# A change to a kernel

A Trainium2 kernel in Tile for eight cores. Each change is traced through the code before it is run; then its result is given, and at the end why.

## The inputs

From the reference program:

~~~python
D_MODEL = 1024
BATCH = 1
SEQ = 256
DEPTH = 2
N_MIXERS = 2
N_POOL_LAYERS = (DEPTH + 1) // 2
N_MOBA_LAYERS = DEPTH // 2
POOL_WINDOWS = (2, 4, 8, 16)
N_POOL_GROUPS = len(POOL_WINDOWS)
POOL_GROUP = D_MODEL // N_POOL_GROUPS
HEAD_DIM = 64
N_HEADS = D_MODEL // HEAD_DIM
MOBA_BLOCK = 256
MOBA_TOPK = 3
Q_CHUNK = 128
NUM_BUCKETS = 32
MAX_DISTANCE = 1024
D_FF = 4 * D_MODEL
EPS = 1e-6
DEPTH_2 = 1
D_CONV = 1024
CONV_K = 31
D_RNN = 1280
LRU_HEADS = 16
LRU_BLOCK = D_RNN // LRU_HEADS
LRU_CONV_K = 4
LRU_C = 8.0
D_FF_2 = ((int(math.ceil(8 * D_MODEL / 3)) + 255) // 256) * 256
IN_SPLITS = (2 * D_CONV, D_RNN, D_RNN, D_MODEL, D_MODEL)
D_IN = sum(IN_SPLITS)
_drawn_inputs = setup_float32
def setup_float32(seed=0):
    out = dict(first_inputs(seed))
    for name, value in second_inputs(seed + 1).items():
        if name != "x":
            out[name + "_2"] = value
    return out
def setup_float32(seed=0):
    import zlib
    import numpy as np
    out = dict(_drawn_inputs(seed))
    spreads = {}
    factors = {'norm_mix': 7.384,
     'norm_mlp': 3.835,
     'pool_scale': 3.608,
     'norm1_g_2': 4.959,
     'b_in_2': 3.388,
     'conv_dw_b_2': 12.495,
     'conv_ln_g_2': 142.965,
     'conv_ln_b_2': 132.477,
     'conv_b_out_2': 92.867,
     'lru_conv_b_2': 12.586,
     'lru_ba_2': 55.546,
     'lru_bx_2': 46.045,
     'norm2_g_2': 17.816,
     'norm_f_g_2': 23.239}
    for name, (base, spread) in spreads.items():
        noise = np.random.default_rng([zlib.crc32(name.encode()), seed]).standard_normal(out[name].shape)
        drawn = base * np.exp(spread * noise) if base else spread * noise
        out[name] = __import__('jax').numpy.asarray(drawn.astype(out[name].dtype))
    for name, factor in factors.items():
        out[name] = (out[name] * factor).astype(out[name].dtype)
    return out
def setup_inputs():
    return {k: jnp.asarray(v).astype(jnp.bfloat16) for k, v in setup_float32(0).items()}
~~~

## The kernel

This version passes the check below. Parts that the changes do not touch are left out, as marked.

~~~python
import math
import numpy as np
import ml_dtypes
import concourse.bass as bass
from concourse import mybir
A = mybir.AluOpType
AF = mybir.ActivationFunctionType
AX = mybir.AxisListType
BF = mybir.dt.bfloat16
F32 = mybir.dt.float32
FH = mybir.dt.float16
G8 = [list(range(8))]
ALL = ("core_a", "core_b", "hbm")
EPS = 1e-6
# ... lines 15 to 73 left out
def kernel(tc, ins, outs):
    nc = tc.nc
    V, S, T, P = nc.vector, nc.scalar, nc.tensor, nc.gpsimd
    out = outs[0]
    from contextlib import ExitStack
    with ExitStack() as es:
        wp = es.enter_context(tc.tile_pool(name="w", bufs=1))
        ap = es.enter_context(tc.tile_pool(name="a", bufs=1))
        psp = es.enter_context(tc.tile_pool(name="ps", bufs=1, space=bass.MemoryType.PSUM))
        es.enter_context(tc.manual_schedule(engines={mybir.EngineType.PE, mybir.EngineType.Activation, mybir.EngineType.SP, mybir.EngineType.DVE, mybir.EngineType.Pool}))
        pid = nc.partition_id()
        def wt(name, shape, dt=BF, tag=None):
            return wp.tile(shape, dt, name=name, tag=tag or name, bufs=1)
        def at(name, shape, dt=BF, tag=None, bufs=1):
            if tag is None:
                return ap.tile(shape, dt, name=name)
            return ap.tile(shape, dt, name=name, tag=tag, bufs=bufs)
        def mmps(name, shape=None, dt=F32):
            return psp.tile(shape or [128, 512], dt, name=name, tag="mm", bufs=4)
        def accps(name, shape=None, dt=F32):
            return psp.tile(shape or [128, 256], dt, name=name, tag="acc", bufs=2)
        def stps(name, shape=None, dt=F32):
            return psp.tile(shape or [128, 256], dt, name=name, tag="st", bufs=2)
        gate = [None]
        def ld(o, i, eng=None):
            if not isinstance(i, bass.AP):
                i = i[:]
            d = (eng or nc.sync).dma_start(out=o, in_=i)
            if eng is None and gate[0] is not None:
                tc.add_manual_dep(d.ins, gate[0].ins.name, mybir.DependencyInfo(mybir.DependencyClass.Sync, mybir.DependencyReason.DATA), reason="load after")
                gate[0] = None
            return d
        cst_d = nc.inline_tensor(_bf(_cst()), name="cst_c")
        oneh_d = nc.inline_tensor(_bf(_onehot()), name="oneh_c")
        seld = nc.inline_tensor(np.tile(np.where(np.arange(16) % 2 == 0, EPS, 1.0).astype(np.float32)[:, None], (1, 128)), name="sel_c")
        stA = at("stA", [32, 128])
        stB = at("stB", [64, 128])
        stC = at("stC", [32, 80])
        where = {}
        fill = {id(stA): 0, id(stB): 0, id(stC): 0}
        def vec(st, name, src, n, eng=None):
            p0 = fill[id(st)]
            where[name] = (st, p0)
            ld(st[p0:p0 + n, :], src, eng)
            fill[id(st)] = p0 + n
# ... lines 119 to 124 left out
        fill[id(st0)] = fill[id(stS)] = fill[id(stL)] = 0
# ... lines 126 to 128 left out
        vec(st0, "c", ins["c"][0].rearrange("(f p) -> f p", p=128), 8)
        ld(x_sb[:], xr[:, :, bass.ds((pid // 2) * 256, 256)], nc.scalar)
        ld(cst[:], cst_d[bass.ds(pid // 2, 1)].rearrange("g p n -> p (g n)"))
        vec(st0, "cown", ins["c"][:, bass.ds(pid * 128, 128)], 1, nc.scalar)
        V.memset(wz[:], 0.0)
        V.memset(stA[:], 0.0)
        V.memset(stB[:], 0.0)
        V.memset(stC[:], 0.0)
        wmA = wt("wmA", [128, 3, 1024], tag="s13")
        ld(wmA[:, 0:2, :], ins["w_mod"][0, bass.ds(pid * 128, 128), 2048:4096].rearrange("p (j n) -> p j n", j=2))
        ld(wmA[:, 2, :], ins["w_mod"][0, bass.ds(pid * 128, 128), 4096:5120])
        dact = at("dact", [1, 1], F32)
        S.activation(out=dact[:], in_=wz[0:1, 0:1], func=AF.Exp)
        wpool = wt("wpool", [128, 2, 128])
        ld(wpool[:], ins["w_pool"][0, 0].rearrange("(k p) n -> p k n", p=128))
        wm0 = ins["w_mod"][0]
        wsc1 = wt("wsc1", [128, 8, 256], tag="s4")
        ld(wsc1[:], wm0.rearrange("(k p) n -> p k n", p=128)[:, :, bass.ds(1024 + (pid // 2) * 256, 256)])
        vec(stS, "bsc1g", ins["b_mod"][0, bass.ds(1024 + (pid // 2) * 256, 256)].rearrange("(f p) -> f p", p=128), 2, nc.scalar)
# ... lines 148 to 159 stand in the diff
        V.memset(ones_b[:], 1.0)
        ones8 = at("ones8", [8, 128], F32)
        V.memset(ones8[:], 1.0)
        epsc = at("epsc", [128, 1], F32)
# ... lines 164 to 166 left out
        GAT = "R p f -> S p R f"
        A2A = "R p S f -> S p R f"
        ROW = "R p f -> S (R p) f"
        class Block:
# ... lines 171 to 175 left out
            def send(self, key, src, kind, pat):
                d, sem = self.dst[key], self.cc.sems[self.at[key]]
                n = self.cc.remote_dma_broadcast_einops(d[:], src[:], remote_sem=sem, **{kind: pat})
                self.cc.wait_inc(sem, n, acquire=[d[:]])
                self.left -= 1
                if self.left == 0:
                    self.cm.__exit__(None, None, None)
        def u_tiles(nm, f16, n=1):
            out = {}
            for h in range(2):
                w = 130 if (h == 0 and f16) else 128
                out[f"U{h}"] = at(f"U{nm}{h}", [128, 8, w], FH if f16 else BF, tag=f"U{h}", bufs=2)
                out[f"R{h}"] = at(f"R{nm}{h}", [8 * n, 128], F32, tag=f"R{n}{h}", bufs=2)
            return out
        def h_tiles(nm, dt=FH, tag="rcv"):
            return {f"{tag}{h}": at(f"{tag}{nm}{h}", [128, 8, 128], dt, tag=f"{tag}{h}") for h in range(2)}
        blk = [None]
        def open_block(**dst):
            blk[0] = Block(**dst)
        open_block(ssq=at("SSQ", [128, 8, 2], F32), modA=at("mrA", [128, 8, 3], F32), **u_tiles("m0", True))
        nw_ = [0]
        def warm(n, w=512):
            if n <= 0:
                return
            nw_[0] += 1
            d = mmps(f"dum{nw_[0]}")
            for _ in range(n):
                T.matmul(d[:, 0:w], wz[:, 0:128], wz[:, 0:w], start=True, stop=True)
        vt_ = {}
        def turn(st, n, w):
            ps = stps(f"vps{len(vt_)}", [w, n], BF)
            T.transpose(ps[:], st[:], ident[0:n, 0:n])
            v = at(f"vecs{len(vt_)}", [w, n], F32)
            V.tensor_copy(out=v[:], in_=ps[:])
            vt_[id(st)] = v
        def vv(name, i=0, n=1):
            st, p0 = where[name]
            return vt_[id(st)][:, p0 + i:p0 + i + n]
        v8 = vv
        def modpart(nm, w, nj):
            ps = stps(f"mp{nm}", [128, 8 * nj])
            for s in range(8):
                for j in range(nj):
                    c = s * nj + j
                    T.matmul(ps[:, c:c + 1], w[:, j, s * 128:(s + 1) * 128], cact[:, 8:9], start=True, stop=True)
            snd = at(f"ms{nm}", [128, 8, nj], F32)
            g = V.tensor_copy(out=snd[:], in_=ps[:].rearrange("p (s j) -> p s j", s=8))
            return (blk[0].dst["mod" + nm[0]], snd), g
        def modsum(nm, rcv, b, nj):
            m = at(f"mo{nm}", [128, nj], F32)
            V.tensor_reduce(out=m[:], in_=rcv[:].rearrange("p r j -> p j r"), op=A.add, axis=AX.X)
            V.tensor_tensor(out=m[:], in0=m[:], in1=b, op=A.add)
            return m
        def scale_of(nm, sc, g):
            m = at(nm, [128, 1], F32)
            V.scalar_tensor_tensor(out=m[:], in0=sc, scalar=1.0, in1=g, op0=A.add, op1=A.mult)
            return m[:]
        wu, wd = [], []
        def load_up(l, c, k):
            if c == 0 and k == 0:
                wu.append(wt(f"wu{l}", [128, 8, 512]))
            cs, ks = slice(c * 256, c * 256 + 256), slice(k * 4, k * 4 + 4)
            return ld(wu[l][:, ks, cs], ins["w_up"][l].rearrange("(k p) n -> p k n", p=128)[:, ks, cs])
        def load_down(l, k, n=2):
            if k == 0:
                wd.append(wt(f"wd{l}", [128, 4, 1024]))
            return ld(wd[l][:, k:k + n, :], ins["w_down"][l].rearrange("(k p) n -> p k n", p=128)[:, k:k + n, :])
        warm(3)
# ... lines 244 to 246 left out
        V.tensor_copy(out=xo[:], in_=x_sb[:, :, bass.ds((pid % 2) * 128, 128)])
        for h in range(2):
            V.scalar_tensor_tensor(out=junk[:, h, :], in0=xo[:, h, :], scalar=1.0, in1=xo[:, h, :], op0=A.mult, op1=A.mult, accum_out=ssq[:, h:h + 1])
        blk[0].send("ssq", ssq, "repeat", GAT)
        P.memset(relb[32:33, :], -1e30)
        vec(stA, "bmod", ins["b_mod"][:].rearrange("l (j d) -> (l j) d", j=6)[:, bass.ds(pid * 128, 128)], 12, nc.gpsimd)
        vec(stA, "pscale", ins["pool_scale"], 1, nc.gpsimd)
        vec(stA, "nmlp", ins["norm_mlp"], 2, nc.gpsimd)
        vec(stA, "nmix", ins["norm_mix"][:, bass.ds(pid * 128, 128)], 2, nc.gpsimd)
        ld(relb[0:32, :], ins["rel_bias"], nc.gpsimd)
        ld(oneh[:], oneh_d[:], nc.gpsimd)
        vec(stL, "lam", ins["lru_lambda_2"][0].rearrange("(h p) -> h p", p=80), 2, nc.gpsimd)
        turn(st0, 9, 128)
        warm(4)
        ce = at("ce", [128, 9], F32)
        S.activation(out=ce[:], in_=vv("c", 0, 9), func=AF.Exp, scale=-1.0)
        V.tensor_scalar(out=ce[:], in0=ce[:], scalar1=1.0, scalar2=None, op0=A.add)
        V.reciprocal(out=ce[:], in_=ce[:])
        cact = at("cact", [128, 9], FH)
        V.tensor_tensor(out=cact[:], in0=ce[:], in1=vv("c", 0, 9), op=A.mult)
        S.activation(out=dact[:], in_=epsc[0:1, :], func=AF.Abs_reciprocal_sqrt)
        r0 = at("r0", [128, 2], F32)
        V.tensor_reduce(out=r0[:], in_=blk[0].dst["ssq"][:].rearrange("p r j -> p j r"), op=A.add, axis=AX.X)
        S.activation(out=r0[:], in_=r0[:], func=AF.Abs_reciprocal_sqrt, scale=1.0 / 1024, bias=epsc[:])
        turn(stS, 4, 128)
        xs = at("xs", [128, 2, 256], FH)
        for h in range(2):
            V.tensor_scalar(out=xs[:, h, :], in0=x_sb[:, h, :], scalar1=r0[:, h:h + 1], scalar2=None, op0=A.mult)
        pl = at("pl", [128, 2, 256], FH)
        plp = [mmps(f"pl{f}", [128, 256]) for f in range(2)]
# ... lines 277 to 279 left out
        V.tensor_copy(out=pl[:, 0, :], in_=plp[0][:])
        S.copy(out=pl[:, 1, :], in_=plp[1][:])
        x0ps = mmps("x0ps", [128, 256], BF)
# ... lines 283 to 285 left out
        S.copy(out=x0[:], in_=x0ps[:])
        load_up(0, 0, 0)
        load_up(0, 0, 1)
        vec(stB, "nfin", ins["norm_final"][:].unsqueeze(0), 1)
# ... lines 290 to 307 stand in the diff
        idh = at("idh", [128, 128], FH)
        V.tensor_copy(out=idh[:], in_=ident[:])
        identf = at("identf", [128, 128], F32)
        V.tensor_copy(out=identf[:], in_=ident[:])
        mps = stps("mps", [128, 2])
        for f in range(2):
            for k in range(8):
                T.matmul(mps[:, f:f + 1], wsc1[:, k, f * 128:(f + 1) * 128], cact[:, k:k + 1], start=(k == 0), stop=(k == 7))
        sc1g = at("sc1g", [128, 2], F32)
# ... lines 317 to 329 stand in the diff
                S.copy(out=eb[:], in_=ps[:])
                ebs.append(eb)
        def toeplitz_out():
            for h in range(2):
                scr = nc.dram_tensor(f"toep{h}", [128 * 513], BF)
                ld(scr[:].rearrange("(p w) -> p w", w=513)[:, 0:384], ebs[h][:])
                scrs.append(scr)
        def toeplitz_in():
            for h in range(2):
                tv = scrs[h][128:128 + 127 * 512 + 512].rearrange("(p w) -> p w", w=512)
# ... lines 340 to 346 stand in the diff
        yps = accps("yps")
        for k in range(2):
            T.matmul(yps[:], wps[:, k, :], pl[:, k, :], start=(k == 0), stop=(k == 1))
        nml64 = at("nml64", [128, 4], F32)
        V.tensor_scalar(out=nml64[:, 0:2], in0=vv("nmlp", 0, 2), scalar1=1.0 / 64, scalar2=None, op0=A.mult)
        V.tensor_scalar(out=nml64[:, 2:3], in0=vv("nmix", 1), scalar1=1.0 / 64, scalar2=None, op0=A.mult)
        class Sender:
            def __init__(self, nm, f16, sh=None, stat=None, n=1):
                self.nm, self.f16, self.sh, self.n = nm, f16, sh, n
                self.stat = ones_b if stat is None else stat
                self.U, self.R, self.u, self.sq = [None] * 2, [None] * 2, [None] * 2, [None] * 2
            def put(self, h, src, scale=None, ufrom=None, kept=None):
                nm = f"{self.nm}{h}"
                w = 130 if (h == 0 and self.f16) else 128
                u = at(f"u{nm}", [128, w], FH if self.f16 else BF, tag=f"u{h}", bufs=2)
# ... lines 362 to 364 left out
                if ufrom is not None:
                    src = ufrom(u, h)
                else:
                    self.du = V.tensor_scalar(out=u[:, 0:128], in0=src, scalar1=scale, scalar2=None, op0=A.mult)
                sq = at(f"sq{nm}", [128, 128], tag=f"sq{h}", bufs=2)
                S.activation(out=sq[:], in_=src, func=AF.Square)
                if kept is not None:
                    kept(h)
                self.u[h], self.sq[h] = u, sq
            def go(self, h, gated=None):
                nm, n = f"{self.nm}{h}", self.n
                ps = stps(f"sps{nm}", [n, 128])
                T.matmul(ps[:], self.stat[:], self.sq[h][:], start=True, stop=True)
                st = at(f"st{nm}", [n, 128], F32, tag=f"strow{n}{h}", bufs=2)
                g = V.tensor_copy(out=st[:], in_=ps[:])
                if gated is not None:
                    gate[0] = g
                    gated()
                blk[0].send(f"U{h}", self.u[h], "repeat", GAT)
                blk[0].send(f"R{h}", st, "repeat", ROW)
                self.U[h], self.R[h] = blk[0].dst[f"U{h}"], blk[0].dst[f"R{h}"]
            def rstat(self, h):
                nm = f"{self.nm}{h}"
                ps = stps(f"rps{nm}", [128, 128])
                T.matmul(ps[:], ones8[:], self.R[h][:], start=True, stop=True)
                r = at(f"r{nm}", [128, 128], F32, tag=f"rr{h}", bufs=2)
                k2 = 4096.0 if self.f16 else 1.0
                S.activation(out=r[:], in_=ps[:], func=AF.Abs_reciprocal_sqrt, scale=1.0 / 1024 / k2, bias=(epsk if self.f16 else epsc)[:])
                return r
        def keep(nm, h, ps):
            xn = at(f"x{nm}{h}", [128, 128], F32, tag=f"xk{h}", bufs=2)
            V.tensor_copy(out=xn[:], in_=ps)
            return xn
        def bc(r, n, p=128):
            return r[0:p, :].unsqueeze(1).to_broadcast([p, n, 128])
# ... lines 400 to 459 stand in the diff
            V.tensor_scalar(out=dg[:], in0=id64[:], scalar1=g[:], scalar2=None, op0=A.mult)
            for h in range(2):
                for k in range(8):
                    T.matmul(acc[h][:], dg[:], rcv[h][:, k, :], start=False, stop=(k == 7))
                yield h, acc[h]
        modA = modsum("A", itA[0], vv("bmod", 2, 3), 3)
        g1p = at("g1p", [128, 1], F32)
        V.tensor_tensor(out=g1p[:], in0=modA[:, 0:1], in1=vv("pscale"), op=A.mult)
        scm0 = scale_of("scm0", modA[:, 2:3], nml64[:, 0:1])
        sd = Sender("m0", True, modA[:, 1:2])
        x1 = []
        for h in range(2):
            xn = at(f"x1{h}", [128, 128], F32, tag=f"xk{h}", bufs=2)
            V.scalar_tensor_tensor(out=xn[:], in0=yps[:, hs(h)], scalar=g1p[:], in1=x0[:, hs(h)], op0=A.mult, op1=A.add)
            x1.append(xn)
            sd.put(h, xn[:], scm0)
            if h == 1:
                gate[0] = sd.du
            else:
                gate[0] = sd.du
# ... lines 480 to 486 stand in the diff
        spm = at("spm", [80, 2], F32)
        wqkv = wt("wqkv", [128, 8, 3, 128])
        wmB = wt("wmB", [128, 5, 1024], tag="s12")
        wmG = wt("wmG", [128, 2, 1024])
# ... lines 491 to 505 stand in the diff
        def partB():
            blk[0].send("modG", modpart("G0", wmG[:, 0:1, :], 1)[0][1], "rearrange", A2A)
            mB["it"], _ = modpart("B", wmB, 2)
# ... lines 509 to 514 stand in the diff
                load_qkv(2)
                toeplitz_in()
        wo = wt("wo", [128, 8, 128])
        def loads2():
            ld(wmB[:, 2:5, :], ins["w_mod"][1, bass.ds(pid * 128, 128), 2048:5120].rearrange("p (j n) -> p j n", j=3))
            ld(wo[:], ins["w_o"][0].rearrange("(k p) n -> p k n", p=128))
            load_up(1, 0, 1)
        vtz = at("vtz", [128, 2, 384], FH)
        qz = [at(f"qz{h}", [128, 2, 128], FH) for h in range(2)]
        def fill0():
            V.memset(vtz[:], 0.0)
            for h in range(2):
                V.memset(qz[h][:], 0.0)
            V.tensor_scalar(out=spa[:], in0=v8("lam", 0, 2), scalar1=-1.0, scalar2=None, op0=A.mult)
            V.tensor_tensor(out=spa[:], in0=spa[:], in1=v8("lam", 0, 2), op=A.max)
        x2 = [None, None]
        for h, ps in mlp("m0", sd, x1, vv("bmod", 5), 0, partB, gated=loads1, after=after0, fill=fill0, late=late0):
            if h == 0:
                modB = modsum("B", mB["it"][0], vv("bmod", 6, 2), 2)
                scat = scale_of("scat", modB[:, 1:2], nml64[:, 2:3])
                sd = Sender("at", True, modB[:, 0:1])
            def kept(h, ps=ps):
                x2[h] = keep("2", h, ps[:])
            sd.put(h, ps[:], scat, kept=kept)
# ... lines 539 to 544 stand in the diff
        def cd_make(eng, k0, k1):
            for k in range(k0, k1):
                eng.tensor_scalar(out=cd[:, k, :], in0=ident[:], scalar1=vv("cdw", k), scalar2=None, op0=A.mult)
        bq = at("bq", [128, 3], F32)
        qk = []
        vps_ = []
        rr = []
        q_, k_, v_ = [], [], []
        sps = []
        pe = [at("peA", [128, 2, 128], FH), at("peB", [128, 2, 256], FH)]
        nmx = [at(f"nmx{h}", [128, 2], F32) for h in range(2)]
        sm = [at(f"sm{h}", [128, 2], F32) for h in range(2)]
        def qkmm(h, mid=None):
            w = 128 if h else 130
            ps = mmps(f"qk{h}", [128, 2, w])
            for t in range(2):
                for k in range(8):
                    T.matmul(ps[:, t, :], wqkv[:, k, t, :], sd.U[h][:, k, :], start=(k == 0), stop=(k == 7))
                if t == 0 and h == 0:
                    sd.go(1, loads2)
                    open_block(**h_tiles("", FH, "O"), modC=at("mrC", [128, 8, 3], F32), **u_tiles("m1", True))
                    cd_make(P, 0, 8)
                if t == 0 and mid is not None:
                    mid()
            return ps
        def qkev(h, ps, r):
            if h == 0:
                V.tensor_scalar(out=bq[:, 0:1], in0=ps[:, 0, 128:129], scalar1=0.125, scalar2=None, op0=A.mult)
            tt = at(f"tq{h}", [128, 128], F32, tag="tv", bufs=2)
            V.tensor_tensor(out=tt[:], in0=ps[:, 0, 0:128], in1=r[:], op=A.mult)
            kk = at(f"k{h}", [128, 128], FH)
            V.tensor_tensor(out=kk[:], in0=ps[:, 1, 0:128], in1=r[:], op=A.mult)
            q = qz[h]
            for e in range(2):
                es_ = slice(e * 64, e * 64 + 64)
                V.tensor_scalar(out=q[es_, e, :], in0=tt[es_, :], scalar1=0.125, scalar2=bq[es_, 0:1], op0=A.mult, op1=A.add)
            q_.append(q)
            k_.append(kk)
        def smm(h):
            tb, n = (TbB, 256) if h else (TbA, 128)
            ps = mmps(f"sp{h}", [128, 2, n])
# ... lines 586 to 590 left out
        def vmm(h):
            w = 128 if h else 130
            ps = mmps(f"v{h}", [128, w])
            for k in range(8):
                T.matmul(ps[:], wqkv[:, k, 2, :], sd.U[h][:, k, :], start=(k == 0), stop=(k == 7))
            return ps
        def vev(h, ps, r):
            if h == 0:
                V.tensor_copy(out=bq[:, 2:3], in_=ps[:, 128:129])
            v = at(f"v{h}", [128, 128], FH)
# ... lines 601 to 606 stand in the diff
            for e in range(2):
                S.activation(out=pe[h][:, e, :], in_=ps[:, e, :], func=AF.Exp, bias=nmx[h][:, e:e + 1], accum_out=sm[h][:, e:e + 1])
        def pnorm(h):
            V.reciprocal(out=sm[h][:], in_=sm[h][:])
            for e in range(2):
                V.tensor_scalar(out=pe[h][:, e, :], in0=pe[h][:, e, :], scalar1=sm[h][:, e:e + 1], scalar2=None, op0=A.mult)
        def ptrans(h):
            n = h + 1
            ps = mmps(f"pt{h}", [128, 2 * n, 128], FH)
            for e in range(2):
                for j in range(n):
                    T.transpose(ps[:, e * n + j, :], pe[h][:, e, hs(j)], idh[:])
            pt = at(f"pt{h}", [128, 2 * n, 128], FH)
            V.tensor_copy(out=pt[:], in_=ps[:])
            return pt
        def av(h, pt):
            n = h + 1
            ps = accps(f"av{h}", [128, 128])
            todo = [(e, j) for e in range(2) for j in range(n)]
            for e, j in todo:
                T.matmul(ps[:], vtz[:, j, e * 128:e * 128 + 128], pt[:, e * n + j, :], start=((e, j) == todo[0]), stop=((e, j) == todo[-1]))
            oT = at(f"oT{h}", [128, 128], FH)
            g = V.tensor_scalar(out=oT[:], in0=ps[:], scalar1=bq[:, 2:3], scalar2=None, op0=A.add)
            return oT, g
        qkA = qkmm(0)
        rA = sd.rstat(0)
        qkev(0, qkA, rA)
        rB_ = []
# ... lines 635 to 683 stand in the diff
            V.tensor_scalar(out=xq[:], in0=x2[h][:], scalar1=scm1, scalar2=None, op0=A.mult)
            x2s.append(xq)
        ld4 = at("ld4", [80, 8, 80])
        hb8 = at("hb8", [80, 4], F32)
        hb = at("hb", [128, 4], F32)
# ... lines 689 to 711 stand in the diff
            ps = accps(f"wops{h}", [128, 128])
            for k in range(8):
                T.matmul(ps[:], wo[:, k, :], O[h][:, k, :], start=(k == 0), stop=(k == 7))
            def u_m1(u, h, ps=ps):
                sd.du = V.scalar_tensor_tensor(out=u[:, 0:128], in0=ps[:], scalar=g1s[:], in1=x2s[h][:], op0=A.mult, op1=A.add)
                xn = at(f"x3{h}", [128, 128], F32, tag=f"xk{h}", bufs=2)
                V.scalar_tensor_tensor(out=xn[:], in0=ps[:], scalar=modC[:, 0:1], in1=x2[h][:], op0=A.mult, op1=A.add)
                x3[h] = xn
                return xn[:]
            sd.put(h, None, ufrom=u_m1)
            gate[0] = sd.du
            if h == 0:
                load_up(1, 1, 1)
                warm(2)
                sd.go(0)
# ... lines 727 to 733 left out
        for nm, base, n in (("ga_", 0, 128), ("gg_", 1024, 128), ("rx", 2048, 160), ("rg", 3328, 160), ("sa", 4608, 128), ("sb", 5632, 128)):
            woff[nm], wbase[nm] = o, (base, n)
            o += n
        def load_in(nm):
            base, n = wbase[nm]
            return ld(win[:, :, woff[nm]:woff[nm] + n], wr[:, :, bass.ds(base + pid * n, n)])
        def loads3():
            load_down(1, 2)
            ld(wmG[:, 1:2, :], ins["w_mod"][1, bass.ds(pid * 128, 128), 5120:6144].unsqueeze(1))
            load_in("ga_")
            load_in("gg_")
        def late1(h, ge):
            if h == 0:
# ... lines 747 to 753 stand in the diff
        w2 = wt("w2", [128, 3, 1024], tag="s6")
        def loads4():
            load_in("rg")
            ld(wlru[:, 0:2, :], ins["lru_wa_2"][0].rearrange("h i j -> i h j"))
            ld(wlru[:, 2:4, :], ins["lru_wx_2"][0].rearrange("h i j -> i h j"))
            load_in("sa")
            load_in("sb")
            ld(wlo[:], ins["lru_w_out_2"][0].rearrange("(k p) n -> p k n", p=80))
            ld(wco[:], ins["conv_w_out_2"][0].rearrange("(k p) n -> p k n", p=128))
        def loads5():
            ld(wmx[:], ins["w_mix_out_2"][0].rearrange("(k p) n -> p k n", p=128))
            for t, nm in enumerate(("ffn_w1_2", "ffn_w3_2")):
                ld(w13[:, :, t, :], ins[nm][0].rearrange("(k p) n -> p k n", p=128))
        def loads6():
            ld(w2[:, 0:2, :], ins["ffn_w2_2"][0, 0:256].rearrange("(k p) n -> p k n", p=128))
            ld(w2[0:96, 2, :], ins["ffn_w2_2"][0, 256:352])
        load_down(1, 0)
        def after1():
            open_block(**h_tiles("m1"), modG=at("mrG1", [128, 8, 1], F32), **u_tiles("b2", False, 2))
# ... lines 773 to 781 left out
        V.tensor_scalar(out=sel1[:], in0=sel4[:], scalar1=0.5, scalar2=None, op0=A.is_lt)
        tiny = at("tiny", [128, 1], F32)
        V.memset(tiny[:], 1e-24)
        upad = at("upad", [128, 30 + 256])
        V.memset(upad[:, 0:30], 0.0)
        rxp = at("rxp", [80, 2, 3 + 256])
# ... lines 788 to 794 stand in the diff
                x4[h] = keep("4", h, ps[:])
            sd.put(h, ps[:], nfn1[:], kept=kept)
            if h == 0:
                warm(2)
                sd.go(0)
        def after2():
            sd.go(1, loads4)
            open_block(LR=at("LR", [8, 512], F32), HG0=at("HG0", [80, 8, 256]), HG1=at("HG1", [80, 8, 256]), **h_tiles("su", BF), **h_tiles("mm", BF, "O"), **u_tiles("ff", False))
        def zmm(nm, h, off, n, mid=None):
            ps = mmps(f"z{nm}{h}", [n, 2, 128])
            for j in range(2):
                for k in range(8):
                    T.matmul(ps[:, j, :], win[:, k, off + j * n:off + j * n + n], sd.U[h][:, k, :], start=(k == 0), stop=(k == 7))
                if mid is not None and j == 0:
# ... lines 809 to 811 left out
        def rtot(h):
            ps = stps(f"pe2{h}", [128, 128])
            T.matmul(ps[:], sel4[:], sd.R[h][:], start=True, stop=True)
            rt[h] = at(f"rt{h}", [128, 128], F32)
            S.activation(out=rt[h][:], in_=ps[:], func=AF.Abs_reciprocal_sqrt, scale=1.0 / 1024, bias=eps2[:])
        def zt(nm, h, ps, n):
            t = at(f"zt{nm}{h}", [n, 2, 128], F32, tag="zt", bufs=6)
            V.tensor_tensor(out=t[:], in0=ps[:], in1=bc(rt[h], 2, n), op=A.mult)
            return t
        def rxev(h, z):
            for e in range(2):
                V.tensor_scalar(out=rxp[:, e, 3 + h * 128:131 + h * 128], in0=z[:, e, :], scalar1=v8("brx", e), scalar2=None, op0=A.add)
        def gated_u(h, z):
            S.activation(out=z[:, 1, :], in_=z[:, 1, :], func=AF.Tanh, scale=0.5, bias=hb[:, 0:1])
            V.scalar_tensor_tensor(out=upad[:, 30 + h * 128:158 + h * 128], in0=z[:, 1, :], scalar=1.0, in1=z[:, 0, :], op0=A.add, op1=A.mult)
        def half_a(z):
            V.tensor_scalar(out=z[:, 0, :], in0=z[:, 0, :], scalar1=0.5, scalar2=hb[:, 3:4], op0=A.mult, op1=A.add)
# ... lines 829 to 837 left out
        S.activation(out=gd[:], in_=epsc[0:1, :], func=AF.Gelu_apprx_tanh)
        prx = zmm("rx", 1, woff["rx"], 80)
        zga.append(zt("ga", 1, pga, 128))
# ... lines 841 to 855 left out
        xps = mmps("xps", [80, 2, 256])
# ... lines 857 to 859 left out
        for e in range(2):
            S.activation(out=xbb[:, e, :], in_=xps[:, e, :], func=AF.Identity, bias=v8("lcb", e))
# ... lines 862 to 865 left out
            V.tensor_scalar(out=xbf[:, e, :], in0=xps[:, e, :], scalar1=v8("lcb", e), scalar2=None, op0=A.add)
# ... lines 867 to 899 left out
        S.activation(out=dact[:], in_=gl[0:1, 1, 255:256], func=AF.Abs_reciprocal_sqrt)
# ... lines 901 to 903 left out
        S.activation(out=sd_[:], in_=tr[:], func=AF.Abs_reciprocal_sqrt, bias=one[0:80, :])
        S.activation(out=sq_[:], in_=tr[:], func=AF.Abs_reciprocal_sqrt, bias=tiny[0:80, :])
# ... lines 906 to 913 left out
        S.activation(out=sd_[:], in_=sd_[:], func=AF.Square)
# ... lines 915 to 922 left out
        S.activation(out=tr[:], in_=sd_[:], func=AF.Identity, scale=2.0, bias=mone[0:80, :])
        V.tensor_tensor(out=sq_[:], in0=sq_[:], in1=ti[:], op=A.mult)
        V.tensor_tensor(out=sq_[:], in0=sq_[:], in1=sd_[:], op=A.mult)
# ... lines 926 to 945 left out
        S.activation(out=gd[:], in_=var[1][0:1, 0:1], func=AF.Silu)
# ... lines 947 to 969 left out
            V.scalar_tensor_tensor(out=xh[:], in0=x4[h][:], scalar=vv("nfin"), in1=r4[h][:], op0=A.mult, op1=A.mult)
# ... lines 971 to 984 left out
            V.scalar_tensor_tensor(out=zs[h][:, 0, :], in0=y[:], scalar=vv("cbo"), in1=zs[h][:, 0, :], op0=A.add, op1=A.mult)
# ... lines 986 to 989 left out
        S.activation(out=dact[:], in_=zs[1][0:1, 0, 0:1], func=AF.Abs_reciprocal_sqrt)
        warm(3)
        sd = Sender("ff", False)
# ... lines 993 to 1038 left out
        S.activation(out=gd[:], in_=r6[0:1, 0:1], func=AF.Silu)
# ... lines 1040 to 1046 left out
        V.tensor_copy(out=nfg[:], in_=nps[:])
        fr, acc = [], []
# ... lines 1049 to 1065 left out
        S.activation(out=dact[:], in_=fs[0:1, 7, 0:1], func=AF.Abs_reciprocal_sqrt)
# ... lines 1067 to 1089 left out
~~~

## The check

Each version is built for the chip and then run in the instruction-level simulator with its race detector on. The run must end, and the outputs must be finite and agree with the reference within bounds. A version can fail by a data race, a semaphore race, a deadlock, NaN or inf, wrong values, a read of memory that it has not written, or a refusal by the build. The simulator fills memory that was never written with NaN and refuses most reads of bytes that still belong to an earlier tile. Tile gives a tile its slot at its first write; tiles of one tag take their slots in the order in which the code first writes them, while other ready work may be reordered; a deadlock over slots is found when the kernel is built.

## Change 1, to the kernel above

~~~diff
--- before.py
+++ after.py
@@ -148,12 +148,6 @@
         vec(stS, "nmixg", ins["norm_mix"][0, bass.ds((pid // 2) * 256, 256)].rearrange("(f p) -> f p", p=128), 2, nc.scalar)
         relb = at("relb", [33, 2])
         oneh = at("oneh", [33, 384])
-        vec(stC, "brx", ins["b_in_2"][0, bass.ds(2048 + pid * 160, 160)].rearrange("(h p) -> h p", p=80), 2, nc.scalar)
-        vec(stC, "brg", ins["b_in_2"][0, bass.ds(3328 + pid * 160, 160)].rearrange("(h p) -> h p", p=80), 2, nc.scalar)
-        vec(stC, "lcw", ins["lru_conv_w_2"][0].rearrange("k (h p) -> (k h) p", p=80), 8, nc.scalar)
-        vec(stC, "lcb", ins["lru_conv_b_2"][0].rearrange("(h p) -> h p", p=80), 2, nc.scalar)
-        vec(stC, "lba", ins["lru_ba_2"][0].rearrange("(h p) -> h p", p=80), 2, nc.scalar)
-        vec(stC, "lbx", ins["lru_bx_2"][0].rearrange("(h p) -> h p", p=80), 2, nc.scalar)
         ident = cst[:, 512:640]
         band = cst[:, 0:512].rearrange("p (k t) -> p k t", k=2)
         ones_b = at("ones_b", [128, 1])
@@ -290,18 +284,14 @@
         vec(stB, "n1g", ins["norm1_g_2"], 1)
         vec(stB, "n2g", ins["norm2_g_2"], 1)
         vec(stB, "cdb", ins["conv_dw_b_2"], 1)
-        vec(stB, "cbo", ins["conv_b_out_2"], 1)
-        vec(stB, "lng", ins["conv_ln_g_2"], 1)
-        vec(stB, "lnb", ins["conv_ln_b_2"], 1)
-        vec(stB, "bin01", ins["b_in_2"][0, 0:2048].rearrange("(j d) -> j d", j=2)[:, bass.ds(pid * 128, 128)], 2)
-        vec(stB, "bin45", ins["b_in_2"][0, 4608:6656].rearrange("(j d) -> j d", j=2)[:, bass.ds(pid * 128, 128)], 2)
-        vec(stB, "cdw", ins["conv_dw_w_2"][0], 31)
         sel4 = at("sel4", [16, 128], F32)
-        ld(sel4[:], seld[:])
         itA, gA = modpart("A", wmA, 3)
         gate[0] = gA
         load_up(0, 1, 0)
         load_up(0, 1, 1)
+        rb8 = at("rb8", [33, 2, 128])
+        for h in range(2):
+            P.tensor_copy(out=rb8[:, h, :], in_=relb[:, h:h + 1].to_broadcast([33, 128]))
         blk[0].send("modA", itA[1], "rearrange", A2A)
         id64 = at("id64", [128, 128], FH)
         V.tensor_scalar(out=id64[:], in0=ident[:], scalar1=64.0, scalar2=None, op0=A.mult)
@@ -317,13 +307,11 @@
         V.tensor_tensor(out=sc1g[:], in0=mps[:, 0:2], in1=vv("bsc1g", 0, 2), op=A.add)
         V.scalar_tensor_tensor(out=sc1g[:], in0=sc1g[:], scalar=1.0, in1=vv("nmixg", 0, 2), op0=A.add, op1=A.mult)
         turn(stA, 32, 128)
-        rb8 = at("rb8", [33, 2, 128])
         TbA = at("TbA", [128, 2, 128])
         TbB = at("TbB", [128, 2, 256])
         ebs, scrs = [], []
         def toeplitz():
             for h in range(2):
-                P.tensor_copy(out=rb8[:, h, :], in_=relb[:, h:h + 1].to_broadcast([33, 128]))
                 ps = stps(f"eps{h}", [128, 384])
                 T.matmul(ps[:], rb8[:, h, :], oneh[:], start=True, stop=True)
                 eb = at(f"eb{h}", [128, 384])
@@ -340,7 +328,6 @@
                 ld(TbA[:, h, :], tv[:, 128:256])
                 ld(TbB[:, h, :], tv[:, 0:256])
         toeplitz()
-        toeplitz_out()
         wps = at("wps", [128, 2, 128], FH)
         for k in range(2):
             V.tensor_scalar(out=wps[:, k, :], in0=wpool[:, k, :], scalar1=sc1g[:, k:k + 1], scalar2=None, op0=A.mult)
@@ -400,60 +387,69 @@
         def mlp(nm, sd, xl, bg, l, extra=None, gated=None, after=None, fill=None, fill2=None, late=None):
             dg = at(f"dg{nm}", [128, 128], FH)
             b_ = [at(f"b{nm}{p}", [128, 2], F32, tag=f"b{p}") for p in range(2)]
-            a2 = []
-            for h in range(2):
+            a2 = [at(f"a2{nm}{h}", [128, 4, 128], FH, tag=f"a2{h}") for h in range(2)]
+            rs, pend = [None, None], []
+            snds = [at(f"snd{nm}{h}", [128, 8, 128], FH, tag=f"snd{h}") for h in range(2)]
+            rcv, acc = [], []
+            def up(h, p):
                 w = 128 if h else 130
-                ah = at(f"a2{nm}{h}", [128, 4, 128], FH, tag=f"a2{h}")
-                a2.append(ah)
-                pend = None
-                r = None
-                for p in range(2):
-                    ps = mmps(f"up{nm}{h}{p}", [128, 2, w])
-                    for j in range(2):
-                        m = 2 * p + j
-                        for k in range(8):
-                            T.matmul(ps[:, j, :], wu[l][:, k, m * 128:(m + 1) * 128], sd.U[h][:, k, :], start=(k == 0), stop=(k == 7))
-                        if h == 0 and m == 0:
-                            sd.go(1, gated)
-                            if after is not None:
-                                after()
-                    if p == 0:
-                        if h == 0 and fill is not None:
-                            fill()
-                        r = sd.rstat(h)
-                    if h == 0:
-                        V.tensor_scalar(out=b_[p][:], in0=ps[:, :, 128], scalar1=0.125, scalar2=None, op0=A.mult)
-                    t = at(f"t{nm}{h}{p}", [128, 2, 128], F32, tag="t", bufs=4)
-                    V.tensor_tensor(out=t[:], in0=ps[:, :, 0:128], in1=bc(r, 2), op=A.mult)
-                    th = at(f"th{nm}{h}{p}", [128, 2, 128], FH, tag="th", bufs=4)
-                    for j in range(2):
-                        S.activation(out=th[:, j, :], in_=t[:, j, :], func=AF.Relu, scale=0.125, bias=b_[p][:, j:j + 1])
-                    if pend is not None:
-                        V.tensor_tensor(out=ah[:, 0:2, :], in0=pend[:], in1=pend[:], op=A.mult)
-                    pend = th
-                V.tensor_tensor(out=ah[:, 2:4, :], in0=pend[:], in1=pend[:], op=A.mult)
-            rcv, acc = [], []
-            for h in range(2):
-                snd = at(f"snd{nm}{h}", [128, 8, 128], FH, tag=f"snd{h}")
-                for q in range(2):
-                    ps = mmps(f"dn{nm}{h}{q}", [128, 4, 128])
-                    for j in range(4):
-                        s = 4 * q + j
-                        for k in range(4):
-                            T.matmul(ps[:, j, :], wd[l][:, k, s * 128:(s + 1) * 128], a2[h][:, k, :], start=(k == 0), stop=(k == 3))
-                    if q == 0:
-                        V.tensor_copy(out=snd[:, 0:4, :], in_=ps[:])
-                    else:
-                        ge = S.copy(out=snd[:, 4:8, :], in_=ps[:])
-                if late is not None:
-                    late(h, ge)
-                blk[0].send(f"rcv{h}", snd, "rearrange", A2A)
+                ps = mmps(f"up{nm}{h}{p}", [128, 2, w])
+                for j in range(2):
+                    m = 2 * p + j
+                    for k in range(8):
+                        T.matmul(ps[:, j, :], wu[l][:, k, m * 128:(m + 1) * 128], sd.U[h][:, k, :], start=(k == 0), stop=(k == 7))
+                    if h == 0 and m == 0:
+                        sd.go(1, gated)
+                        if after is not None:
+                            after()
+                if p == 0:
+                    if h == 0 and fill is not None:
+                        fill()
+                    rs[h] = sd.rstat(h)
                 if h == 0:
-                    extra()
+                    V.tensor_scalar(out=b_[p][:], in0=ps[:, :, 128], scalar1=0.125, scalar2=None, op0=A.mult)
+                t = at(f"t{nm}{h}{p}", [128, 2, 128], F32, tag="t", bufs=4)
+                V.tensor_tensor(out=t[:], in0=ps[:, :, 0:128], in1=bc(rs[h], 2), op=A.mult)
+                th = at(f"th{nm}{h}{p}", [128, 2, 128], FH, tag="th", bufs=4)
+                for j in range(2):
+                    S.activation(out=th[:, j, :], in_=t[:, j, :], func=AF.Relu, scale=0.125, bias=b_[p][:, j:j + 1])
+                pend.append((h, p, th))
+                if len(pend) > 1:
+                    square()
+            def square():
+                h, p, th = pend.pop(0)
+                V.tensor_tensor(out=a2[h][:, 2 * p:2 * p + 2, :], in0=th[:], in1=th[:], op=A.mult)
+            def down(h, q):
+                ps = mmps(f"dn{nm}{h}{q}", [128, 4, 128])
+                for j in range(4):
+                    s = 4 * q + j
+                    for k in range(4):
+                        T.matmul(ps[:, j, :], wd[l][:, k, s * 128:(s + 1) * 128], a2[h][:, k, :], start=(k == 0), stop=(k == 3))
+                if q == 0:
+                    V.tensor_copy(out=snds[h][:, 0:4, :], in_=ps[:])
+                else:
+                    V.tensor_copy(out=snds[h][:, 4:6, :], in_=ps[:, 0:2, :])
+                    ge = S.copy(out=snds[h][:, 6:8, :], in_=ps[:, 2:4, :])
+                    if late is not None:
+                        late(h, ge)
+                    blk[0].send(f"rcv{h}", snds[h], "rearrange", A2A)
+            def first(h):
                 ps = accps(f"sum{nm}{h}", [128, 128])
                 T.matmul(ps[:], identf[:], xl[h][:], start=True, stop=False)
                 rcv.append(blk[0].dst[f"rcv{h}"])
                 acc.append(ps)
+            up(0, 0)
+            up(0, 1)
+            up(1, 0)
+            down(0, 0)
+            down(0, 1)
+            extra()
+            first(0)
+            up(1, 1)
+            square()
+            down(1, 0)
+            down(1, 1)
+            first(1)
             if fill2 is not None:
                 fill2()
             g = modsum(f"G{nm}", blk[0].dst["modG"], bg, 1)
@@ -480,7 +476,7 @@
                 load_down(0, 0, 1)
                 warm(3)
                 sd.go(0)
-                warm(2)
+                warm(3)
         sp_ = at("sp_", [80, 2], F32)
         spa = at("spa", [80, 2], F32)
         spu = at("spu", [80, 2], F32)
@@ -491,15 +487,27 @@
         def load_qkv(t):
             return ld(wqkv[:, :, t, :], ins["w_qkv"][0].rearrange("(k p) n -> p k n", p=128)[:, :, bass.ds(t * 1024 + pid * 128, 128)])
         load_down(0, 1, 2)
+        toeplitz_out()
         turn(stL, 2, 80)
-        turn(stB, 64, 128)
-        turn(stC, 32, 80)
         def loads1():
             load_down(0, 3, 1)
             ld(wmB[:, 0:2, :], ins["w_mod"][1, bass.ds(pid * 128, 128), 0:2048].rearrange("p (j n) -> p j n", j=2))
             ld(wmG[:, 0:1, :], ins["w_mod"][0, bass.ds(pid * 128, 128), 5120:6144].unsqueeze(1))
             load_qkv(0)
             load_qkv(1)
+            vec(stB, "cbo", ins["conv_b_out_2"], 1)
+            vec(stB, "lng", ins["conv_ln_g_2"], 1)
+            vec(stB, "lnb", ins["conv_ln_b_2"], 1)
+            vec(stB, "bin01", ins["b_in_2"][0, 0:2048].rearrange("(j d) -> j d", j=2)[:, bass.ds(pid * 128, 128)], 2)
+            vec(stB, "bin45", ins["b_in_2"][0, 4608:6656].rearrange("(j d) -> j d", j=2)[:, bass.ds(pid * 128, 128)], 2)
+            vec(stB, "cdw", ins["conv_dw_w_2"][0], 31)
+            vec(stC, "brx", ins["b_in_2"][0, bass.ds(2048 + pid * 160, 160)].rearrange("(h p) -> h p", p=80), 2)
+            vec(stC, "brg", ins["b_in_2"][0, bass.ds(3328 + pid * 160, 160)].rearrange("(h p) -> h p", p=80), 2)
+            vec(stC, "lcw", ins["lru_conv_w_2"][0].rearrange("k (h p) -> (k h) p", p=80), 8)
+            vec(stC, "lcb", ins["lru_conv_b_2"][0].rearrange("(h p) -> h p", p=80), 2)
+            vec(stC, "lba", ins["lru_ba_2"][0].rearrange("(h p) -> h p", p=80), 2)
+            vec(stC, "lbx", ins["lru_bx_2"][0].rearrange("(h p) -> h p", p=80), 2)
+            ld(sel4[:], seld[:])
         def after0():
             open_block(**h_tiles("m0"), modB=at("mrB", [128, 8, 2], F32), modG=at("mrG0", [128, 8, 1], F32), **u_tiles("at", True))
         mB = {}
@@ -509,6 +517,22 @@
             blk[0].send("modB", mB["it"][1], "rearrange", A2A)
         def partG():
             blk[0].send("modG", modpart("G1", wmG[:, 1:2, :], 1)[0][1], "rearrange", A2A)
+            P.tensor_scalar(out=spu[:], in0=spu[:], scalar1=-1.0, scalar2=None, op0=A.add)
+            P.tensor_tensor(out=nf2[:, 1:2], in0=vv("nfin"), in1=vv("nfin"), op=A.mult)
+            P.tensor_scalar(out=spm[:], in0=spu[:], scalar1=0.0, scalar2=None, op0=A.is_equal)
+            P.tensor_tensor(out=nfn1[:], in0=vv("nfin"), in1=vv("n1g"), op=A.mult)
+            P.tensor_tensor(out=spu[:], in0=spu[:], in1=spm[:], op=A.add)
+            P.tensor_scalar(out=hb[:, 0:1], in0=vv("bin01", 1), scalar1=0.5, scalar2=None, op0=A.mult)
+            P.tensor_scalar(out=hb[:, 1:3], in0=vv("bin45", 0, 2), scalar1=0.5, scalar2=None, op0=A.mult)
+            P.tensor_tensor(out=sp_[:], in0=sp_[:], in1=spu[:], op=A.divide)
+            P.tensor_scalar(out=hb[:, 3:4], in0=vv("bin01", 0), scalar1=0.5, scalar2=None, op0=A.mult)
+            P.tensor_tensor(out=sp_[:], in0=sp_[:], in1=spm[:], op=A.add)
+            P.tensor_scalar(out=spm[:], in0=v8("lam", 0, 2), scalar1=-1.0, scalar2=0.0, op0=A.mult, op1=A.max)
+            P.tensor_tensor(out=sp_[:], in0=sp_[:], in1=spa[:], op=A.mult)
+            P.tensor_scalar(out=hb8[:, 0:2], in0=v8("lba", 0, 2), scalar1=0.5, scalar2=None, op0=A.mult)
+            P.tensor_tensor(out=sp_[:], in0=sp_[:], in1=spm[:], op=A.add)
+            P.tensor_scalar(out=hb8[:, 2:4], in0=v8("lbx", 0, 2), scalar1=0.5, scalar2=None, op0=A.mult)
+            P.tensor_scalar(out=sp_[:], in0=sp_[:], scalar1=2.0, scalar2=None, op0=A.mult)
         def late0(h, ge):
             if h == 0:
                 gate[0] = ge
@@ -539,6 +563,8 @@
             if h == 0:
                 gate[0] = sd.du
                 load_up(1, 0, 0)
+                turn(stB, 64, 128)
+                turn(stC, 32, 80)
                 warm(2)
                 sd.go(0)
         cd = wt("cd", [128, 31, 128], tag="wd0")
@@ -601,6 +627,9 @@
             V.tensor_tensor(out=v[:], in0=ps[:, 0:128], in1=r[:], op=A.mult)
             v_.append(v)
         def smax(h, ps):
+            if h == 0:
+                V.tensor_reduce(out=nmx[h][:], in_=ps[:], op=A.max, axis=AX.X, negate=True)
+                return
             for e in range(2):
                 V.tensor_reduce(out=nmx[h][:, e:e + 1], in_=ps[:, e, :], op=A.max, axis=AX.X, negate=True)
         def sexp(h, ps):
@@ -635,49 +664,54 @@
         def mid():
             rB_.append(sd.rstat(1))
             S.activation(out=dact[:], in_=rB_[0][0:1, 0:1], func=AF.Exp)
+        vtps = [None, None]
+        def vturn(h):
+            vtps[h] = stps(f"vtps{h}", [128, 128], FH)
+            T.transpose(vtps[h][:], v_[h][:], idh[:])
+        def vput(h):
+            V.tensor_copy(out=vtz[:, h, :].rearrange("p (e c) -> p e c", c=192)[:, :, 0:64], in_=vtps[h][:].rearrange("p (e c) -> p e c", c=64))
         vA = vmm(0)
         qkB = qkmm(1, mid)
         rB = rB_[0]
+        vev(0, vA, rA)
         spA = smm(0)
         smax(0, spA)
         qkev(1, qkB, rB)
         sexp(0, spA)
-        warm(2)
-        vev(0, vA, rA)
+        vturn(0)
+        warm(1)
         spB = smm(1)
+        vput(0)
+        pnorm(0)
         vB = vmm(1)
-        itC, gC = modpart("C", wmB[:, 2:5, :], 3)
-        blk[0].send("modC", itC[1], "rearrange", A2A)
-        pnorm(0)
+        ptA = ptrans(0)
         smax(1, spB)
         sexp(1, spB)
+        itC, gC = modpart("C", wmB[:, 2:5, :], 3)
+        oA, goA = av(0, ptA)
         vev(1, vB, rB)
-        vtps = stps("vtps", [128, 2, 128], FH)
-        for h in range(2):
-            T.transpose(vtps[:, h, :], v_[h][:], idh[:])
-        warm(2)
-        ptA = ptrans(0)
-        for h in range(2):
-            V.tensor_copy(out=vtz[:, h, :].rearrange("p (e c) -> p e c", c=192)[:, :, 0:64], in_=vtps[:, h, :].rearrange("p (e c) -> p e c", c=64))
-        warm(1)
-        oA, goA = av(0, ptA)
+        vturn(1)
         blk[0].send("O0", oA, "repeat", GAT)
+        blk[0].send("modC", itC[1], "rearrange", A2A)
         gate[0] = goA
         load_up(1, 1, 0)
+        vput(1)
         pnorm(1)
+        warm(1)
+        ptB = ptrans(1)
+        warm(1)
+        oB, goB = av(1, ptB)
+        blk[0].send("O1", oB, "repeat", GAT)
         S.activation(out=spa[:], in_=spa[:], func=AF.Exp, scale=-1.0)
         V.tensor_scalar(out=spu[:], in0=spa[:], scalar1=1.0, scalar2=None, op0=A.add)
         S.activation(out=sp_[:], in_=spu[:], func=AF.Ln)
         S.activation(out=dact[:], in_=epsc[0:1, :], func=AF.Abs_reciprocal_sqrt)
-        ptB = ptrans(1)
-        oB, goB = av(1, ptB)
-        blk[0].send("O1", oB, "repeat", GAT)
         modC = modsum("C", itC[0], vv("bmod", 8, 3), 3)
         scm1 = scale_of("scm1", modC[:, 2:3], nml64[:, 1:2])
         g1s = at("g1s", [128, 1], F32)
         V.tensor_tensor(out=g1s[:], in0=modC[:, 0:1], in1=scm1, op=A.mult)
         O = [blk[0].dst["O0"], blk[0].dst["O1"]]
-        cd_make(P, 8, 15)
+        cd_make(P, 8, 13)
         x2s = []
         for h in range(2):
             xq = at(f"x2s{h}", [128, 128], F32)
@@ -689,23 +723,6 @@
         nf2 = at("nf2", [128, 2])
         nfn1 = at("nfn1", [128, 1], F32)
         V.memset(nf2[:, 0:1], 1.0)
-        V.tensor_scalar(out=spu[:], in0=spu[:], scalar1=-1.0, scalar2=None, op0=A.add)
-        V.tensor_tensor(out=nf2[:, 1:2], in0=vv("nfin"), in1=vv("nfin"), op=A.mult)
-        V.tensor_scalar(out=spm[:], in0=spu[:], scalar1=0.0, scalar2=None, op0=A.is_equal)
-        V.tensor_tensor(out=nfn1[:], in0=vv("nfin"), in1=vv("n1g"), op=A.mult)
-        V.tensor_tensor(out=spu[:], in0=spu[:], in1=spm[:], op=A.add)
-        V.tensor_scalar(out=hb[:, 0:1], in0=vv("bin01", 1), scalar1=0.5, scalar2=None, op0=A.mult)
-        V.reciprocal(out=spu[:], in_=spu[:])
-        V.tensor_scalar(out=hb[:, 1:3], in0=vv("bin45", 0, 2), scalar1=0.5, scalar2=None, op0=A.mult)
-        V.tensor_tensor(out=sp_[:], in0=sp_[:], in1=spu[:], op=A.mult)
-        V.tensor_scalar(out=hb[:, 3:4], in0=vv("bin01", 0), scalar1=0.5, scalar2=None, op0=A.mult)
-        V.tensor_tensor(out=sp_[:], in0=sp_[:], in1=spm[:], op=A.add)
-        V.tensor_scalar(out=spm[:], in0=v8("lam", 0, 2), scalar1=-1.0, scalar2=0.0, op0=A.mult, op1=A.max)
-        V.tensor_tensor(out=sp_[:], in0=sp_[:], in1=spa[:], op=A.mult)
-        V.tensor_scalar(out=hb8[:, 0:2], in0=v8("lba", 0, 2), scalar1=0.5, scalar2=None, op0=A.mult)
-        V.tensor_tensor(out=sp_[:], in0=sp_[:], in1=spm[:], op=A.add)
-        V.tensor_scalar(out=hb8[:, 2:4], in0=v8("lbx", 0, 2), scalar1=0.5, scalar2=None, op0=A.mult)
-        V.tensor_scalar(out=sp_[:], in0=sp_[:], scalar1=2.0, scalar2=None, op0=A.mult)
         sd = Sender("m1", True, modC[:, 1:2])
         x3 = [None, None]
         for h in range(2):
@@ -747,7 +764,8 @@
                 gate[0] = ge
                 load_in("rx")
         def prep1():
-            cd_make(P, 15, 31)
+            cd_make(P, 13, 31)
+        def fill2_1():
             for k in range(8):
                 P.tensor_scalar(out=ld4[:, k, :], in0=ident[0:80, 0:80], scalar1=v8("lcw", k), scalar2=None, op0=A.mult)
         w13 = wt("w13", [128, 8, 2, 352], tag="s12")
@@ -788,7 +806,7 @@
         V.memset(rxp[:, :, 0:3], 0.0)
         x4 = [None, None]
         sd = (sd,)
-        for h, ps in mlp("m1", sd[0], x3, vv("bmod", 11), 1, partG, gated=loads3, after=after1, fill=prep1, late=late1):
+        for h, ps in mlp("m1", sd[0], x3, vv("bmod", 11), 1, partG, gated=loads3, after=after1, fill=prep1, fill2=fill2_1, late=late1):
             if h == 0:
                 sd = Sender("b2", False, stat=nf2, n=2)
             def kept(h, ps=ps):
~~~

### Trace

1. The hunks, in order.
 - Hunk 1 removes six stC loads from the scalar queue.
 - Hunk 2 removes the stB loads from `cbo` to `cdw` and the sel4 load. It adds `rb8` and its two Pool copies before the modA send.
 - Hunk 3 removes the old `rb8` tile and its copies.
 - Hunk 4 removes the early `toeplitz_out()`.
 - Hunk 5 splits `mlp` into `up`, `square`, `down` and `first`, with a new order; tags mm, acc, st, t, th, a2, snd.
 - Hunk 6 changes warm(2) to warm(3).
 - Hunk 7 calls `toeplitz_out()` later, drops two turns, and puts the moved loads into `loads1`.
 - Hunk 8 moves the softplus and vector preparation to Pool inside `partG`, with a divide.
 - Hunk 9 puts `turn(stB)` and `turn(stC)` into the x2 loop.
 - Hunk 10 makes `smax(0)` one reduction.
 - Hunk 11 reorders attention, gives vtps one tile per half, and ends a `cd_make` at 13.
 - Hunk 12 removes the Vector preparation.
 - Hunks 13 and 14 set `cd_make(P, 13, 31)` and move ld4 to `fill2`.

2. Moved vectors: are rows and names still written before the first `vv`? stB gets nfin, n1g, n2g, cdb (rows 0 to 3), then cbo, lng, lnb (4 to 6), bin01 (7, 8), bin45 (9, 10), cdw (11 to 41). The total is 42 of 64. stC takes 2+2+8+2+2+2 = 18 of 32. `V.memset` writes all rows earlier, so the unused rows are defined. `loads1` runs through `sd.go(1, gated)` inside `up(0, 0)`; `turn(stB, 64, 128)` follows the first yield of that same `mlp`. The first printed reader is `cd_make(P, 0, 8)` in `qkmm(0)`, after the turn. `fill0` reads only "lam", in stL, whose turn stays before. sel4 is next read near `sel1`, after `loads1`. No name is read early.

3. Can the turn wait for ever on the sync queue? `gate[0] = g` is consumed by `load_down(0, 3, 1)`, and `g` is a Vector copy already in its queue. wmB is the first s12 tile in the printed code, and wmG and wqkv are their own tags. Nothing before the stB loads waits on something after the turn. That closes it.

4. rb8 and the Toeplitz path. relb row 32 comes from `P.memset(relb[32:33, :], -1e30)` and rows 0 to 31 from a gpsimd DMA, both earlier in Pool order than the new copies. The matmul in `toeplitz` reads rb8 after both. `toeplitz_out()` reads `ebs`, filled by the earlier `toeplitz()`, and appends to `scrs`; `toeplitz_in()` indexes scrs inside `late0`, later in trace order. The Trainium skill's DMA page warns that a DMA reading what another wrote needs the first one's completion semaphore. Tile tracks the write-then-read dependency per access and emits semaphores, and the pair still runs write then read, so moving the write closer does not lose it. rb8 is written before its matmul, and relb before rb8.

5. `mlp` by hand. up(0,0): pend = [00]. up(0,1): append, length 2, `square()` pops 00 and writes a2[0][:, 0:2]. up(1,0): pops 01 and writes a2[0][:, 2:4]. down(0,0) and down(0,1) then read a complete a2[0]. up(1,1) pops 10, the explicit `square()` pops 11, so a2[1] is complete before down(1,0). th and t have four buffers for four uses. `b_` is written at h == 0 for both p, before h == 1 reads it. `up` calls `square` only after it is defined.

6. Does up(1,0) before down(0) create a cross-core circle? It needs U1 and R1, sent by `sd.go(1, gated)` within up(0,0), before any rcv is sent. Every core sends before it waits. The new block from `after()` holds rcv0, rcv1, modB, modG, U0, U1, R0, R1 for m0, that is eight; the sends are rcv0, modG, modB, rcv1 and the four of the next Sender. The count closes at zero. For m1 the order is the same with modG alone.

7. PSUM in `mlp`. Mm tiles: up00, up01, up10, dn00 fill four slots; dn01 reuses up00, freed by Vector work issued earlier. up11 reuses up01, dn10 reuses up10, dn11 reuses dn00, all freed by earlier Vector work. acc: sum0 opens with start=True in its own bank before up(1,1), and its group continues with start=False; up(1,1) writes mm banks, so the clear does not reach it. In the q == 1 half, Vector reads `ps[:, 0:2, :]` and Scalar reads `ps[:, 2:4, :]` of one bank. The Trainium skill's PSUM page says even read against read collides there. Tile serializes two engines on one bank of one tensor, so Scalar is ordered against Vector. `late` receives the Scalar copy and the send reads all of snds. This closes.

8. Attention slots and circular waits. Mm order: qk0, v0, qk1, sp0, dum, sp1, v1, pt0, dum, pt1, dum. dum has a free slot at the latest once qkev(0) has freed qk0's; sp1 once `vev(0, vA, rA)`, which now precedes smm(0), has freed v0's; v1 once qkev(1) has freed qk1's; pt0 once smax(0) and sexp(0) have freed sp0's; pt1 once sexp(1) has freed sp1's. Each releasing instruction precedes the tile's first write in trace order. Vector order is vev0, smax0, qkev1, vput0, pnorm0, ptA copy, smax1, mpC copy, oA, vev1, vput1. PE order is vturn0, sp1, v1, ptA, mpC, av0, vturn1. Each Vector wait on a PE item is on an earlier one, and the reverse; Vector also waits on Scalar, as pnorm0 on sexp(0), likewise issued earlier.

9. Does av(0) read an unwritten half of vtz? n = 1 gives j = 0 only, so vtz[:, 0, :]. `vput(0)` writes columns 0:64 and 192:256; `fill0` zeroed the rest. vtz[:, 1, :] is filled by vput(1) before av(1). vtps[h] is FH like v and idh. smax(0) reduces [128, 2, 128] on X into nmx[0], [128, 2], one value per head as before. That block sends U0, R0, U1, R1, O0, O1 and modC, seven for seven keys.

10. Pool work in `partG`. hb, hb8, nf2, nfn1, spu, spm, sp_, spa exist by the m1 call. All are SBUF, so Pool may read them. The values: spu = u−1, spm = 1 where zero, spu+spm is never zero, `sp_ = ln(u)/spu`, plus spm, times spa, plus max(−lam, 0), times 2. spm is rewritten only after spu has used it, yet `sp_ + spm` must use the first spm: it stands one line above the overwrite. The next `sp_ + spm` uses the second. That matches the removed sequence, with divide for reciprocal and multiply. The Trainium skill does not say whether Pool's tensor_tensor takes divide, so a build refusal stays a small possibility. Printed readers come later: nf2 in `Sender("b2", ...)`, nfn1 in its put, hb in `gated_u`. Lines 727-733 and 773-781, left out, lie between; nothing printed there reads these.

11. Remaining: `cd_make` covers 0–8, 8–13, 13–31, all 31 taps. ld4 is written in `fill2_1` after `turn(stC)`, before the printed convolution stage. The Exp, spu and Ln chain only moves after the O1 send, still before `partG`. SBUF growth is nil.

12. Weighing: no ordering, slot or coverage fault follows. The riskiest access is the two-engine read of one bank in `down`, closed by Tile's same-bank serialization; the remaining doubt is divide on Pool. The forecast is a pass.

Verdict before the run: it passes the check (chance of passing: 82 in 100).

### Result

The version was refused by the build.

~~~text
AssertionError: tensor_tensor on nc.gpsimd: divide with in0 dt.float32, in1 dt.float32 and out dt.float32 has no Pool-engine datapath: with a floating-point out the Pool engine runs only pow, or add, subtract and mult on floating-point inputs (neuron-cc: NCC_IBIR766 "the Pool engine only supports pow/add/subtract/mult for float TensorTensor", or NCC_IXCG966 / NCC_IXCG083 when in0 is a 32- or 64-bit integer); use nc.vector.tensor_tensor
~~~

## Trying a fix

Step 10 named it: `P.tensor_tensor(out=sp_[:], in0=sp_[:], in1=spu[:], op=A.divide)` is the refused divide, with sp_ and spu both dt.float32. Pool offers only pow, add, subtract and mult there. Vector must supply the reciprocal of the adjusted spu, leaving Pool a mult, as in the removed sequence.

~~~diff
--- before.py
+++ after.py
@@ -525,5 +525,6 @@
             P.tensor_scalar(out=hb[:, 0:1], in0=vv("bin01", 1), scalar1=0.5, scalar2=None, op0=A.mult)
             P.tensor_scalar(out=hb[:, 1:3], in0=vv("bin45", 0, 2), scalar1=0.5, scalar2=None, op0=A.mult)
-            P.tensor_tensor(out=sp_[:], in0=sp_[:], in1=spu[:], op=A.divide)
+            V.reciprocal(out=spu[:], in_=spu[:])
+            P.tensor_tensor(out=sp_[:], in0=sp_[:], in1=spu[:], op=A.mult)
             P.tensor_scalar(out=hb[:, 3:4], in0=vv("bin01", 0), scalar1=0.5, scalar2=None, op0=A.mult)
             P.tensor_tensor(out=sp_[:], in0=sp_[:], in1=spm[:], op=A.add)
~~~

The reciprocal and mult repeat the arithmetic of the passing version, and every printed Pool tensor_tensor in `partG` is then add or mult. The new Vector item waits only for earlier Pool work, so no circle forms, and no tile is added. The hidden risk is the later Pool tensor_scalar with mult and max, which the refused build never reached, or a fault in the reordered attention. A pass remains the likelier result. Chance of passing: 80 in 100.

The patched version passed the check.

The pass confirms the cause and the forecast: with `V.reciprocal` and a Pool mult the build accepts `partG`, and the simulator run ends clean, but nothing was run on a chip. The patch cures the fault. It gives up the single divide and puts one operation back on Vector, which there waits for Pool's add into `spu`. The printed code shows no second divide to mend. The change's other hunks passed together and were not tested singly.

## Why change 1 failed

The deciding rule comes from the message: a Pool `tensor_tensor` with a floating-point output has a fixed list of operations, and divide is not on it. Before the change the chain stood on Vector, as `V.reciprocal(out=spu[:], in_=spu[:])` and a multiply, so the rule never applied. The message names that instruction's operation and dtypes, and no slot, value or semaphore.

On a chip. The build refuses this version, so no program exists and nothing reaches a chip.

The trace in hindsight. Step 10 saw the divide and checked its value, but left its legality on Pool open as "a small possibility". Step 12 carried that doubt into a pass at 82.

The diff itself showed the question: the removed block had `V.reciprocal` and `A.mult`, and among the printed lines divide appears only in the new Pool line. A new operation on a new engine deserved a much larger share of the forecast, though nothing printed before the run's message gives Pool's list of float operations.

Step 11's "SBUF growth is nil" was stated without a sum, but it holds: the diff moves `rb8` and adds no SBUF tile. Step 7's reliance on Tile's serialization is supported for two different engines on one bank, and the patched version passed with that access in place.

To carry over. When elementwise work moves from Vector to Pool, check each `tensor_tensor` op against what Pool runs on floats: by the message, pow, add, subtract and mult, not divide. Count an op that is new on its engine as a main risk when nothing at hand says that the engine has it.
